# A change to a kernel

A Trainium2 kernel in Tile for eight cores. Each change is traced through the code before it is run; then its result is given, and at the end why.

## The inputs

From the reference program:

~~~python
D_MODEL = 1024
BATCH = 1
SEQ = 1024
DEPTH = 1
ATT_HEADS = 4
ATT_QK_DIM = 64
ATT_V_DIM = 2 * ATT_QK_DIM
ATT_WIDTH = ATT_HEADS * ATT_V_DIM
Q_BLOCK = 128
NEG_LOGIT = -1e30
REL_BUCKETS = 32
REL_MAX_DIST = 128
LRU_WIDTH = 512
LRU_BLOCKS = 8
LRU_BLOCK_W = LRU_WIDTH // LRU_BLOCKS
LRU_CONV = 4
LRU_C = 8.0
SC_WIDTH = 512
SC_CONV = 3
CF_WIDTH = 512
CF_CONV = 31
N_BRANCH = 4
BRANCH_WIDTH = 512
FFN_HIDDEN = -(-8 * D_MODEL // (3 * 256)) * 256
PLE_DIM = 256
EPS = 1e-6
IN_WIDTHS = (ATT_WIDTH, ATT_WIDTH, ATT_WIDTH,
             LRU_WIDTH, LRU_WIDTH,
             SC_WIDTH, SC_WIDTH, SC_WIDTH,
             CF_WIDTH, CF_WIDTH,
             N_BRANCH * D_MODEL)
IN_TOTAL = sum(IN_WIDTHS)
kernel_name = "hybrid_parallel_gated_mixers"
_first_inputs = setup_float32
_narrow_inputs = setup_float32
~~~

The reference program's inputs, by name, type and shape, before any split over the cores:

~~~text
x: bfloat16 [1, 1024, 1024]
p: bfloat16 [1, 1, 1024, 256]
rel_bias: bfloat16 [32, 4]
g_pre_mix: bfloat16 [1, 1024]
w_in: bfloat16 [1, 1024, 9216]
att_lambda: bfloat16 [1, 4, 64]
att_subnorm_g: bfloat16 [1, 128]
lru_conv_w: bfloat16 [1, 4, 512]
lru_conv_b: bfloat16 [1, 512]
lru_wa: bfloat16 [1, 8, 64, 64]
lru_ba: bfloat16 [1, 8, 64]
lru_wx: bfloat16 [1, 8, 64, 64]
lru_bx: bfloat16 [1, 8, 64]
lru_lambda: bfloat16 [1, 512]
sc_conv_w: bfloat16 [1, 3, 512]
cf_conv_w: bfloat16 [1, 31, 512]
cf_conv_b: bfloat16 [1, 512]
cf_ln_g: bfloat16 [1, 512]
cf_ln_b: bfloat16 [1, 512]
gate_b: bfloat16 [1, 4, 1024]
w_branch: bfloat16 [1, 4, 512, 1024]
w_o: bfloat16 [1, 1024, 1024]
g_post_mix: bfloat16 [1, 1024]
g_pre_ffn: bfloat16 [1, 1024]
w_ffn_in: bfloat16 [1, 1024, 5632]
w_ffn_out: bfloat16 [1, 2816, 1024]
g_post_ffn: bfloat16 [1, 1024]
w_ple_in: bfloat16 [1, 256, 1024]
g_ple: bfloat16 [1, 1024]
w_ple_gate: bfloat16 [1, 1024, 1024]
~~~

## The kernel

This version passes the check below.

~~~python
import math
from contextlib import ExitStack
import numpy as np
import concourse.bass as bass
from concourse import mybir
from concourse.libnrt import logical_to_physical_core_id
from concourse.libnrt import CoreAddress, get_dma_mask_from_physical
from concourse.masks import make_identity
A = mybir.AluOpType
AF = mybir.ActivationFunctionType
AX = mybir.AxisListType
BF = mybir.dt.bfloat16
F32 = mybir.dt.float32
GROUP = [list(range(8))]
ALL = ("core_a", "core_b", "hbm")
EPS = 1e-6
S = 1024
D = 1024
FH = 2816
EVAC = (0, 4, 1, 5, 2, 6, 3, 7)
def input_shard_spec():
    last = (None, None, ALL)
    return {
        "x": (None, ALL, None),
        "rel_bias": (None, ("core_a", "core_b")),
        "p": (None, None, ALL, None),
        "lru_conv_w": last,
        "lru_conv_b": (None, ALL),
        "lru_wa": (None, ALL, None, None),
        "lru_ba": (None, ALL, None),
        "lru_wx": (None, ALL, None, None),
        "lru_bx": (None, ALL, None),
        "lru_lambda": (None, ALL),
        "sc_conv_w": last,
        "cf_conv_w": last,
        "cf_conv_b": (None, ALL),
        "cf_ln_g": (None, ALL),
        "cf_ln_b": (None, ALL),
        "gate_b": last,
        "w_branch": (None, None, None, ALL),
    }
def bucket_table():
    m = np.arange(640)
    d = 383 - m
    n = np.maximum(d, 0)
    nf = np.maximum(n, 1).astype(np.float32)
    large = 16 + (np.log(nf / np.float32(16)) / np.float32(math.log(8.0)) * np.float32(16)).astype(np.int32)
    b = np.where(n < 16, n, np.minimum(large, 31))
    t = np.zeros((33, 640), np.float32)
    ok = d >= 0
    t[b[ok], m[ok]] += 8.0
    t[31, m[ok]] -= 8.0
    t[32, ~ok] = -1e30
    return t
def kernel(tc, ins, outs):
    nc = tc.nc
    ins = {k: v[tuple(slice(None) for _ in v.shape)] for k, v in ins.items()}
    pid = nc.partition_id()
    par_pe = nc.tensor.partition_id() % 2
    hd = pid // 2
    x = ins["x"][0]
    out = outs[0][0]
    win = ins["w_in"][0].rearrange("(k p) c -> p k c", p=128)
    table = nc.inline_tensor(bucket_table())
    def act(out, in_, func, **kw):
        return nc.scalar.activation(out=out, in_=in_, func=func, **kw)
    def stt(out, in0, scalar, in1, op0, op1, **kw):
        return nc.vector.scalar_tensor_tensor(out=out, in0=in0, scalar=scalar, in1=in1, op0=op0, op1=op1, **kw)
    def ts(out, in0, s1, op0, s2=None, op1=None, eng=None):
        e = eng or nc.vector
        if op1 is None:
            return e.tensor_scalar(out=out, in0=in0, scalar1=s1, scalar2=None, op0=op0)
        return e.tensor_scalar(out=out, in0=in0, scalar1=s1, scalar2=s2, op0=op0, op1=op1)
    def tt(out, in0, in1, op, eng=None):
        return (eng or nc.vector).tensor_tensor(out=out, in0=in0, in1=in1, op=op)
    def mm(out, lhsT, rhs, start, stop, **kw):
        return nc.tensor.matmul(out, lhsT=lhsT, rhs=rhs, start=start, stop=stop, **kw)
    PE = mybir.EngineType.PE
    KB = 1024
    with ExitStack() as top:
        cp = top.enter_context(tc.tile_pool(name="const", bufs=1))
        bp = top.enter_context(tc.tile_pool(name="big", bufs=1))
        tp = top.enter_context(tc.tile_pool(name="tmp", bufs=2))
        dp = top.enter_context(tc.tile_pool(name="dram", bufs=1, space=bass.MemoryType.DRAM))
        def at(off, shape, dt, name, **kw):
            return bp.tile(list(shape), dt, name=name, offset=off, **kw)
        xown = cp.tile([128, D], BF, name="xown")
        nc.sync.dma_start(out=xown[:], in_=x)
        ident = cp.tile([128, 128], BF, name="ident")
        make_identity(nc, ident[:])
        mhalf = cp.tile([128, 8], F32, name="mhalf")
        nc.vector.memset(mhalf[:], -0.5)
        def rsqrt(out, ss, scale, n=1, eps=EPS):
            t = tp.tile([128, n], F32, name=f"rs_t{n}")
            ts(t[:], ss, scale, A.mult, eps, A.add)
            return nc.gpsimd.tensor_tensor(out=out, in0=t[:], in1=mhalf[:, 0:n], op=A.pow)
        prm = cp.tile([45, 64], BF, name="prm")
        rows = [
            ("cf_conv_w", 31), ("lru_conv_w", 4), ("sc_conv_w", 3), ("lru_conv_b", 1), ("cf_conv_b", 1),
            ("cf_ln_g", 1), ("cf_ln_b", 1), ("lru_ba", 1), ("lru_bx", 1), ("lru_lambda", 1),
        ]
        prm2 = cp.tile([8, 128], BF, name="prm2")
        prm3 = cp.tile([21, 128], BF, name="prm3")
        tab = cp.tile([33, 640], BF, name="tab")
        rb = cp.tile([33, 1], BF, name="rb")
        nc.vector.memset(rb[:], 1.0)
        wab = cp.tile([128, 2, 128], BF, name="wab")
        nc.vector.memset(wab[:], 0.0)
        nc.scalar.dma_start(out=prm2[:], in_=ins["g_pre_mix"].rearrange("o (k p) -> (o k) p", p=128))
        nc.scalar.dma_start(out=rb[0:32, :], in_=ins["rel_bias"])
        nc.gpsimd.dma_start(out=tab[:], in_=table[:])
        r0 = 0
        idx = {}
        late = []
        for nm, n in rows:
            src = ins[nm][0] if n > 1 or nm in ("lru_ba", "lru_bx") else ins[nm]
            if r0 < 39:
                nc.gpsimd.dma_start(out=prm[r0:r0 + n, :], in_=src)
            else:
                late.append((r0, n, src))
            idx[nm] = r0
            r0 += n
        prmT = cp.tile([128, 45], F32, name="prmT")
        gpmT = cp.tile([128, 8], F32, name="gpmT")
        prm3T = cp.tile([128, 21], F32, name="prm3T")
        gate_hb = cp.tile([128, 4], F32, name="gate_hb")
        sg8 = cp.tile([128, 1], F32, name="sg8")
        nlam = cp.tile([128, 1], F32, name="nlam")
        band = cp.tile([128, 384], BF, name="band")
        hb = cp.tile([128, 8], F32, name="hb")
        alam = cp.tile([128, 4, 64], BF, name="alam")
        ebr = cp.tile([128, D], BF, name="ebr")
        MT = cp.tile([128, 8, 128], BF, name="MT")
        gpm = cp.tile([128, D], BF, name="gpm")
        gpf = cp.tile([128, D], BF, name="gpf")
        def P(nm, off=0):
            return prmT[:, idx[nm] + off:idx[nm] + off + 1]
        hT = [at((80 + 4 * a) * KB, [128, 8, 2, 128], BF, f"hT{a}") for a in range(4)]
        def H(k, h):
            return hT[k // 2][:, 4 * h:4 * h + 4, k % 2, :]
        dg2 = at(64 * KB + 1792, [128, 2, 16, 64], BF, "dg2")
        feats = {}
        gated = []
        names = ["lru_x", "lru_g", "sc_b", "sc_c", "sc_x", "cf_a", "cf_g"]
        def late_dma(**kw):
            gated.append(nc.sync.dma_start(**kw))
        def load_w(key, col, off, start=nc.sync.dma_start):
            t = at(off, [128, 8, 128], BF, f"w_{key}")
            start(out=t[:], in_=win[:, :, bass.ds(col, 128)])
            feats[key] = t
        def load_f(key):
            i = names.index(key)
            t = at((54 + i) * KB, [128, 8, 64], BF, f"w_{key}")
            gated.append(nc.sync.dma_start(out=t[:], in_=win[:, :, bass.ds(pid * 64 + 1536 + 512 * i, 64)]))
            feats[key] = t
        load_w("k", hd * 128 + 512, 48 * KB)
        load_w("q", hd * 128, 50 * KB)
        load_w("v", hd * 128 + 1024, 52 * KB)
        for r0, n, src in late:
            nc.sync.dma_start(out=prm[r0:r0 + n, :], in_=src)
        nc.sync.dma_start(out=prm3[0:4, :], in_=ins["gate_b"][0])
        nc.sync.dma_start(out=prm3[4:5, :], in_=ins["att_subnorm_g"])
        nc.sync.dma_start(out=prm3[5:13, :], in_=ins["g_pre_ffn"].rearrange("o (k p) -> (o k) p", p=128))
        nc.sync.dma_start(out=prm3[13:21, :], in_=ins["g_ple"].rearrange("o (k p) -> (o k) p", p=128))
        nc.sync.dma_start(out=alam[:].rearrange("p a b -> p (a b)"),
                          in_=ins["att_lambda"].rearrange("o a b -> o (a b)").broadcast_to([128, 256]))
        for k in ("cf_g", "cf_a", "lru_x", "lru_g"):
            load_f(k)
        for h in range(2):
            for j, nm in enumerate(("lru_wa", "lru_wx")):
                late_dma(out=wab[h * 64:(h + 1) * 64, j, h * 64:(h + 1) * 64], in_=ins[nm][0, 0])
        for k in ("sc_x", "sc_c", "sc_b"):
            load_f(k)
        cbb = cp.tile([128, 2, 64], BF, name="cbb")
        for h in range(2):
            late_dma(out=cbb[:, h, :], in_=ins["cf_conv_b"].broadcast_to([128, 64]))
        for j, b in enumerate((0, 1, 2, 3)):
            load_w(f"g{b}", pid * 128 + 5120 + 1024 * b, (96 + 2 * j) * KB, late_dma)
        wb_att = at(166 * KB, [128, 4, 128], BF, "wb_att")
        late_dma(out=wb_att[:], in_=ins["w_branch"][0, 0].rearrange("(h p) n -> p h n", p=128))
        wbs = {}
        for j, b in enumerate((1, 2, 3)):
            w = at((160 + 2 * j) * KB, [128, 8, 128], BF, f"wb{b}")
            for h in range(2):
                late_dma(
                    out=w[h * 64:(h + 1) * 64], in_=ins["w_branch"][0, b].rearrange("(r c) n -> c r n", c=64))
            wbs[b] = w
        late_dma(out=gpm[:], in_=ins["g_post_mix"].broadcast_to([128, D]))
        late_dma(out=gpf[:], in_=ins["g_post_ffn"].broadcast_to([128, D]))
        chain = []
        def wload(dst, src):
            d = nc.sync.dma_start(out=dst, in_=src)
            if len(chain) >= 3 or gated:
                tc.add_manual_dep(
                    d.ins, (chain[-3] if len(chain) >= 3 else gated[-1]).ins.name,
                    mybir.DependencyInfo(mybir.DependencyClass.Sync, mybir.DependencyReason.DATA), reason="throttle")
            chain.append(d)
        def big(src, off, name):
            k = int(src.shape[1])
            t = at(off, [128] + [int(s) for s in src.shape[1:]], BF, name)
            for a in range(0, k, 2):
                wload(t[:, a:a + 2], src[:, a:a + 2])
            return t
        wfi = ins["w_ffn_in"][0].rearrange("(k p) (two c) -> p k two c", p=128, two=2)
        def load_w1(j, off):
            cw = 512 if j < 5 else 256
            t = at(off, [128, 8, 2, cw], BF, f"w1_{j}")
            for two in range(2):
                for a in range(0, 8, 4):
                    wload(t[:, a:a + 4, two, :], wfi[:, a:a + 4, two, j * 512:j * 512 + cw])
            return t
        Y = {b: at(off * KB, [128, 8, 512], BF, f"Y{b}") for b, off in ((0, 120), (1, 128), (2, 136), (3, 144))}
        stg = cp.tile([128, 8, 16], F32, name="stg")
        ps1 = ExitStack()
        pa = ps1.enter_context(tc.tile_pool(name="psA", bufs=2, space=bass.MemoryType.PSUM))
        ps1.enter_context(tc.manual_schedule(engines={PE}))
        def mmA(shape=(128, 512), dt=F32):
            return pa.tile(list(shape), dt, name="mmA")
        def mmT(shape=(128, 512), dt=F32):
            return pa.tile(list(shape), dt, name="mmT")
        scores = ExitStack()
        psc = scores.enter_context(tc.tile_pool(name="psS", bufs=2, space=bass.MemoryType.PSUM))
        def scp_(shape=(128, 2, 512)):
            return psc.tile(list(shape), F32, name="sc")
        early = ExitStack()
        early.enter_context(tc.manual_schedule(engines={mybir.EngineType.DVE, mybir.EngineType.Activation,
                                                        mybir.EngineType.Pool}))
        def keep_clock(ps, n, w=512):
            for _ in range(n):
                mm(ps[:, 0:w], ident[:], xown[:, 0:w], True, True, skip_group_check=True)
        gather = ExitStack()
        cc = gather.enter_context(tc.collective(replica_groups=GROUP, shared_outs=[t[:] for t in hT], sems=4))
        pt2 = mmT((128, 8), BF)
        nc.tensor.transpose(pt2[:], prm2[:], ident[0:8, 0:8])
        idle = scp_((128, 512))
        keep_clock(idle, 7)
        keep_clock(idle, 1, 128)
        junk = [at((136 + h) * KB, [128, 512], BF, f"junk{h}") for h in range(2)]
        sso = [tp.tile([128, 1], F32, name=f"sso{h}") for h in range(2)]
        act(junk[0][:], xown[:, 0:512], AF.Square, accum_out=sso[0][:])
        stt(junk[1][:], xown[:, 512:1024], 1.0, xown[:, 512:1024], A.mult, A.mult, accum_out=sso[1][:])
        vo = tp.tile([128, 3], F32, name="vo")
        ts(vo[:, 0:1], sso[1][:], 1.0 / D, A.mult, EPS, A.add)
        stt(vo[:, 1:2], sso[0][:], 1.0 / D, vo[:, 0:1], A.mult, A.add)
        nc.gpsimd.tensor_tensor(out=vo[:, 2:3], in0=vo[:, 1:2], in1=mhalf[:, 0:1], op=A.pow)
        nc.vector.tensor_copy(gpmT[:], pt2[:])
        xd = cp.tile([128, 128], BF, name="xd")
        ts(xd[:], ident[:], vo[:, 2:3], A.mult)
        hown = [at(138 * KB + 512 * a, [128, 2, 128], BF, f"hown{a}") for a in range(4)]
        incs = []
        for a in range(4):
            if a:
                keep_clock(idle, 1, 128)
            for c in range(2):
                k = 2 * a + c
                pt = (mmA, mmT)[c]((128, 128))
                mm(pt[:], xown[:, k * 128:(k + 1) * 128], xd[:], True, True)
                dst, gk = hown[a][:, c, :], gpmT[:, k:k + 1]
                if c:
                    first = act(dst, pt[:], AF.Copy, scale=gk)
                else:
                    ts(dst, pt[:], gk, A.mult)
            incs.append(cc.remote_dma_broadcast_einops(
                hT[a][:].rearrange("p r k t -> p r (k t)"), hown[a][:].rearrange("p k t -> p (k t)"),
                remote_sem=cc.sems[a], repeat="R p f -> S p R f"))
        for a in range(4):
            cc.wait_inc(cc.sems[a], incs[a], acquire=[hT[a][:]])
        gather.close()
        for d in gated:
            tc.add_manual_dep(
                d.ins, first.ins.name,
                mybir.DependencyInfo(mybir.DependencyClass.Sync, mybir.DependencyReason.DATA), reason="exchange first")
        keep_clock(idle, 1)
        keep_clock(idle, 2, 128)
        rbb = at(142 * KB, [33, 128], BF, "rbb")
        nc.vector.tensor_copy(rbb[:], rb[:].broadcast_to([33, 128]))
        wv = at(140 * KB, [128, 640], BF, "wv")
        for c0, cw in ((0, 512), (512, 128)):
            pbt = mmA()
            mm(pbt[:, 0:cw], rbb[:], tab[:, c0:c0 + cw], True, True)
            nc.scalar.copy(wv[:, c0:c0 + cw], pbt[:, 0:cw])
        scr = dp.tile([128 * 640 + 640], BF, name="scr")
        nc.scalar.dma_start(out=scr[0:128 * 640].rearrange("(p f) -> p f", p=128), in_=wv[:])
        qT = at(63 * KB, [128, 512], BF, "qT")
        kT = at(61 * KB, [128, S], BF, "kT")
        V = at(64 * KB + 5888, [128, 8, 128], BF, "V")
        kps, vps = {}, {}
        def kproj(h, ks):
            if 0 in ks:
                kps[h] = mmA()
            ps = kps[h]
            for k in ks:
                mm(ps[:], feats["k"][:, k, :], H(k, h), k == 0, k == 7)
            if 7 in ks:
                nc.vector.tensor_copy(kT[:, h * 512:(h + 1) * 512], ps[:])
        def qproj(ks):
            if 0 in ks:
                kps["q"] = mmT()
            ps = kps["q"]
            for k in ks:
                v = hT[k // 2][:].rearrange("p (i two) k t -> p i two k t", two=2)
                mm(ps[:], feats["q"][:, k, :], v[:, :, bass.ds(par_pe, 1), k % 2, :], k == 0, k == 7)
            if 7 in ks:
                nc.scalar.copy(qT[:], ps[:])
        def vproj(h, ks):
            if 0 in ks:
                vps[h] = scp_()[:, 0, :].rearrange("p (j n) -> p j n", j=4) if h else mmT((128, 4, 128))[:]
            ps = vps[h]
            for j in range(4):
                for k in ks:
                    mm(ps[:, j, :], hT[k // 2][:, 4 * h + j, k % 2, :], feats["v"][:, k, :], j == 0 and k == 0, k == 7,
                       skip_group_check=True)
            if 7 in ks:
                nc.scalar.copy(V[:, h * 4:(h + 1) * 4, :], ps)
        att = {}
        sct = {}
        def qk(i):
            n = 256 * (i + 1)
            if i < 2:
                t = sct[i] = scp_()
                sc = [t[:, 0, :], t[:, 1, :]]
            else:
                sc = [scp_((128, S))[:] for _ in range(2)]
            b0 = n - 384
            for c0 in range(0, n, 512):
                cw = min(512, n - c0)
                for m in range(2):
                    mm(sc[m][:, c0:c0 + cw], qT[m * 64:(m + 1) * 64, i * 128:(i + 1) * 128],
                       kT[m * 64:(m + 1) * 64, c0:c0 + cw], True, False, skip_group_check=True)
            for c0 in range(0, n, 512):
                lo, hi = max(c0, b0, 0), min(c0 + 512, n)
                if lo >= hi:
                    continue
                for m in range(2):
                    mm(sc[m][:, lo:hi], ident[:], band[:, lo - b0:hi - b0], False, True, skip_group_check=True)
            att[i] = sc
        prs = {}
        def smax(i):
            n = 256 * (i + 1)
            sc = att[i]
            mx = tp.tile([128, 2], F32, name="mx")
            if i < 2:
                nc.vector.reduce_max(mx[:], sct[i][:, :, 0:n], axis=AX.X)
            else:
                for m in range(2):
                    nc.vector.reduce_max(mx[:, m:m + 1], sc[m][:, 0:n], axis=AX.X)
            nm = tp.tile([128, 2], F32, name="nm")
            ts(nm[:], mx[:], -0.125, A.mult)
            prs[i] = nm
        def sexp(i):
            n = 256 * (i + 1)
            sc, nm = att[i], prs[i]
            pr = []
            sm = tp.tile([128, 2], F32, name="sm")
            for m in range(2):
                pm = at((104 + 4 * m + 2 * (i % 2)) * KB, [128, S], BF, f"pm{m}_{i}")
                act(pm[:, 0:n], sc[m][:, 0:n], AF.Exp, scale=0.125, bias=nm[:, m:m + 1], accum_out=sm[:, m:m + 1])
                pr.append(pm)
            prs[i] = [pr, sm]
        def sfin(i):
            sm = prs[i][1]
            nc.vector.reciprocal(sm[:], sm[:])
            cs = [tp.tile([128, 128], BF, name=f"dm{m}") for m in range(2)]
            ts(cs[0][:], ident[:], sm[:, 0:1], A.mult)
            ts(cs[1][:], ident[:], sm[:, 1:2], A.mult, nlam[:], A.mult)
            prs[i] = [prs[i][0], cs]
        pts = {}
        def ptrans(i, engs):
            pr, cs = prs[i]
            PT = at((112 + 2 * (i % 2)) * KB, [128, 8, 128], BF, f"PT{i}")
            nch = 2 * i + 2
            for c0 in range(0, nch, 4):
                ptp = mmT((128, 4, 128))
                cn = min(4, nch - c0)
                for c in range(cn):
                    for m in range(2):
                        mm(ptp[:, c, :], pr[m][:, (c0 + c) * 128:(c0 + c + 1) * 128], cs[m][:], m == 0, m == 1)
                if engs[c0 // 4] == "v":
                    nc.vector.tensor_copy(PT[:, c0:c0 + cn, :], ptp[:, 0:cn, :])
                else:
                    nc.scalar.copy(PT[:, c0:c0 + cn, :], ptp[:, 0:cn, :])
            pts[i] = PT
        ons = {}
        yat = at(116 * KB, [128, 512], BF, "yat")
        def pv(i):
            nch = 2 * i + 2
            op = mmT((128, 128))
            for c in range(nch):
                mm(op[:], pts[i][:, c, :], V[:, c, :], c == 0, c == nch - 1)
            oj = tp.tile([128, 128], BF, name="oj")
            os_ = tp.tile([128, 1], F32, name="os_")
            act(oj[:], op[:], AF.Square, accum_out=os_[:])
            ons[i] = (op, os_)
        def norm(i):
            op, os_ = ons[i]
            orr = tp.tile([128, 1], F32, name="orr")
            rsqrt(orr[:], os_[:], 1.0 / 128)
            on = tp.tile([128, 128], BF, name="on")
            ons[i] = (op, orr, on)
        def scal(i):
            op, orr, on = ons[i]
            ts(on[:], op[:], orr[:], A.mult)
            ons[i] = on
        ots = {}
        def ot(i):
            otp = mmT((128, 128), BF)
            nc.tensor.transpose(otp[:], ons[i][:], ident[:])
            ots[i] = otp
        def scalp(i):
            ts(yat[:, i * 128:(i + 1) * 128], ots[i][:], sg8[:], A.mult)
        def proj64(key, alloc=mmA):
            ps = alloc()
            w = feats[key]
            for k in range(8):
                for h in range(2):
                    mm(ps[h * 64:(h + 1) * 64, :], w[:, k, :], H(k, h), k == 0, k == 7)
            return ps
        w2 = at(64 * KB + 13248, [128, 2, 16], F32, "w2")
        fold = at(64 * KB + 13376, [128, 64], BF, "fold")
        def pair_taps():
            nc.vector.memset(w2[:], 0.0)
            tt(fold[:], ident[:, 0:64], ident[:, 64:128], A.add)
            for h in range(2):
                own, other = slice(h * 64, h * 64 + 64), slice(64 - h * 64, 128 - h * 64)
                ts(w2[own, h, :], prmT[own, 0:31:2], 0.5, A.mult)
                ts(w2[other, h, 0:15], prmT[other, 1:30:2], 0.5, A.mult)
            for h in range(2):
                tt(dg2[:, h], fold[:].unsqueeze(1).broadcast_to([128, 16, 64]),
                   w2[:, h].unsqueeze(2).broadcast_to([128, 16, 64]), A.mult, eng=nc.gpsimd)
        def params():
            prmd = cp.tile([45, 2, 64], BF, name="prmd")
            nc.vector.tensor_copy(prmd[:, 0, :], prm[:])
            nc.vector.tensor_copy(prmd[:, 1, :], prm[:])
            pt = mmT((128, 46), BF)
            nc.tensor.transpose(pt[:, 0:45], prmd[:].rearrange("p a b -> p (a b)"), ident[0:45, 0:45])
            nc.vector.tensor_copy(prmT[:], pt[:, 0:45])
        params()
        ts(hb[:, 0:1], P("lru_ba"), 0.5, A.mult)
        ts(hb[:, 1:2], P("lru_bx"), 0.5, A.mult)
        ts(hb[:, 4:5], P("cf_ln_g"), 0.5, A.mult)
        ts(hb[:, 5:6], P("cf_ln_b"), 0.5, A.mult)
        sp = tp.tile([128, 4], F32, name="sp")
        lamv = P("lru_lambda")
        ts(sp[:, 0:1], lamv, -1.0, A.mult)
        tt(sp[:, 1:2], sp[:, 0:1], lamv, A.min)
        act(sp[:, 1:2], sp[:, 1:2], AF.Exp)
        act(sp[:, 1:2], sp[:, 1:2], AF.Ln, bias=1.0)
        ts(sp[:, 2:3], sp[:, 0:1], 0.0, A.max)
        tt(sp[:, 3:4], sp[:, 1:2], sp[:, 2:3], A.add)
        ts(hb[:, 2:3], sp[:, 3:4], 4.0, A.mult)
        ts(hb[:, 3:4], sp[:, 3:4], -4.0, A.mult)
        keep_clock(idle, 1)
        lm = at(143 * KB, [128, 2, 64], F32, "lm")
        ls = tp.tile([128, 2], F32, name="ls")
        for j in range(2):
            tt(lm[:, j], alam[:, 2 * j], alam[:, 2 * j + 1], A.mult)
        nc.vector.tensor_reduce(out=ls[:], in_=lm[:], axis=AX.X, op=A.add)
        act(ls[:], ls[:], AF.Exp)
        tt(nlam[:], ls[:, 1:2], ls[:, 0:1], A.subtract)
        ts(nlam[:], nlam[:], -0.2, A.add)
        par = pid % 2
        nc.gpsimd.dma_start(
            out=band[:],
            in_=scr[bass.ds(255 - par * 128, 128 * 639)].rearrange("(p f) -> p f", p=128)[:, 0:384],
        )
        pair_taps()
        for a in range(4):
            ks = (2 * a, 2 * a + 1)
            kproj(0, ks)
            qproj(ks)
            if a < 3:
                kproj(1, ks)
                vproj(0, ks)
                vproj(1, ks)
        kproj(1, ks)
        vproj(1, ks)
        W = [at(64 * KB + 7936 + 1088 * h, [128, 544], BF, f"W{h}") for h in range(2)]
        nc.vector.memset(W[0][0:64, 0:30], 0.0)
        nc.vector.memset(W[0][64:128, 541:544], 0.0)
        nc.vector.memset(W[1][0:64, 541:544], 0.0)
        XR = at(64 * KB + 10112, [128, 3 + 512], BF, "XR")
        nc.vector.memset(XR[0:64, 0:3], 0.0)
        qk(0)
        smax(0)
        sexp(0)
        qk(1)
        vproj(0, ks)
        smax(1)
        sexp(1)
        pt = mmT((128, 22), BF)
        nc.tensor.transpose(pt[:, 0:21], prm3[:], ident[0:21, 0:21])
        nc.vector.tensor_copy(prm3T[:], pt[:, 0:21])
        ts(sg8[:], prm3T[:, 4:5], 0.8, A.mult)
        ts(gate_hb[:], prm3T[:, 0:4], 0.5, A.mult)
        ts(prm3T[:, 13:21], prm3T[:, 13:21], 0.5 * math.sqrt(D), A.mult)
        sfin(0)
        pg_ = proj64("cf_g")
        th = tp.tile([128, 512], BF, name="th", tag="s1k", bufs=3)
        act(th[:], pg_[:], AF.Tanh, scale=0.5)
        sfin(1)
        ptrans(0, "v")
        ptrans(1, "v")
        qk(2)
        pa_ = proj64("cf_a")
        pv(0)
        pv(1)
        smax(2)
        sexp(2)
        norm(0)
        norm(1)
        stt(W[0][0:64, 30:542], th[0:64, :], 1.0, pa_[0:64, :], A.add, A.mult)
        stt(W[1][64:128, 30:542], th[64:128, :], 1.0, pa_[64:128, :], A.add, A.mult)
        scal(0)
        scal(1)
        nc.scalar.copy(W[1][64:128, 0:30], W[0][0:64, 512:542])
        nc.scalar.copy(W[0][64:128, 0:541], W[0][0:64, 1:542])
        sfin(2)
        nc.vector.tensor_copy(W[1][0:64, 0:541], W[1][64:128, 1:542])
        pl_ = proj64("lru_x")
        nc.scalar.copy(XR[:, 3:], pl_[:])
        nc.scalar.copy(XR[64:128, 0:3], XR[0:64, 512:515])
        qk(3)
        smax(3)
        ptrans(2, "aa")
        sexp(3)
        pg2 = proj64("lru_g")
        gx = tp.tile([128, 512], BF, name="gx", tag="s1k", bufs=3)
        nc.scalar.copy(gx[:], pg2[:])
        ot(0)
        ot(1)
        cvp = mmA((128, 4, 128))
        UN = at(118 * KB, [128, 8, 64], F32, "UN")
        def conv(j):
            for h in range(2):
                for t in range(16):
                    mm(cvp[:, j, h * 64:(h + 1) * 64], W[h][:, j * 128 + 2 * t:j * 128 + 2 * t + 128],
                       dg2[:, h, t, :], t == 0, t == 15)
        XC = at(64 * KB + 12224, [128, 512], BF, "XC")
        xa = [tp.tile([128, 512], F32, name=f"xa{a}", tag="s2k") for a in range(2)]
        ts(xa[0][:], XR[:, 0:512], prmT[:, 31:32], A.mult, P("lru_conv_b"), A.add)
        stt(xa[1][:], XR[:, 1:513], prmT[:, 32:33], xa[0][:], A.mult, A.add)
        conv(0)
        pv(2)
        scalp(0)
        scalp(1)
        stt(xa[0][:], XR[:, 2:514], prmT[:, 33:34], xa[1][:], A.mult, A.add)
        sfin(3)
        stt(XC[:], XR[:, 3:515], prmT[:, 34:35], xa[0][:], A.mult, A.add)
        g2 = tp.tile([128, 512], F32, name="g2", tag="s2k")
        act(g2[:], gx[:], AF.Square)
        norm(2)
        ts(g2[:], g2[:], 0.044715, A.mult, 1.0, A.add)
        tt(g2[:], g2[:], gx[:], A.mult)
        scal(2)
        gel = at(117 * KB, [128, 512], BF, "gel")
        act(gel[:], g2[:], AF.Tanh, scale=math.sqrt(2.0 / math.pi))
        conv(1)
        conv(2)
        ptrans(3, "va")
        MT3 = at(110 * KB, [128, 8, 128], BF, "MT3")
        exch = ExitStack()
        cx = exch.enter_context(
            tc.collective(replica_groups=GROUP, shared_outs=[Y[b][:] for b in range(4)] + [stg[:], MT[:], MT3[:]],
                          sems=7))
        def send(i, dst, mine):
            inc = cx.remote_dma_broadcast_einops(dst, mine, remote_sem=cx.sems[i], repeat="R p f -> S p R f")
            cx.wait_inc(cx.sems[i], inc, acquire=[dst])
        def alltoall(i, dst, src):
            inc = cx.remote_dma_broadcast_einops(
                dst[:], src[:].rearrange("p (s f) -> p s f", s=8), remote_sem=cx.sems[i],
                rearrange="R p S f -> S p R f")
            cx.wait_inc(cx.sems[i], inc, acquire=[dst[:]])
        stt(gel[:], gel[:], 1.0, gx[:], A.add, A.mult)
        conv(3)
        ot(2)
        scalp(2)
        pv(3)
        scores.close()
        pgp = ps1.enter_context(
            tc.tile_pool(name="psG", bufs=4, space=bass.MemoryType.PSUM, reuse_waits="tile"))
        def mmG(shape=(128, 512), dt=F32):
            return pgp.tile(list(shape), dt, name="mmG")
        CX = at(64 * KB + 11168, [128, 2 + 512], BF, "CX")
        nc.vector.memset(CX[0:64, 0:2], 0.0)
        tt(UN[:].rearrange("p (j h) c -> p j h c", h=2), cvp[:].rearrange("p j (h c) -> p j h c", h=2),
           cbb[:].unsqueeze(1).broadcast_to([128, 4, 2, 64]), A.add)
        norm(3)
        rp = mmG()
        mm(rp[:], wab[:, 0, :], XC[:], True, True)
        ip = mmG()
        mm(ip[:], wab[:, 1, :], XC[:], True, True)
        thr = at(167 * KB, [128, 512], F32, "thr")
        act(thr[:], rp[:], AF.Tanh, scale=0.5, bias=hb[:, 0:1])
        sq = tp.tile([128, 8, 64], F32, name="sq", tag="s2k")
        act(sq[:], UN[:], AF.Square)
        st = cp.tile([128, 2, 8], F32, name="st")
        nc.vector.tensor_reduce(out=st[:, 0, :], in_=UN[:], axis=AX.X, op=A.add)
        scal(3)
        nc.vector.tensor_reduce(out=st[:, 1, :], in_=sq[:], axis=AX.X, op=A.add)
        send(4, stg[:], st[:].rearrange("p a b -> p (a b)"))
        thi = at(169 * KB, [128, 512], F32, "thi")
        act(thi[:], ip[:], AF.Tanh, scale=0.5, bias=hb[:, 1:2])
        tq = at(171 * KB, [128, 512], F32, "tq")
        act(tq[:], thr[:], AF.Tanh, scale=hb[:, 2:3], bias=hb[:, 2:3])
        av = at(173 * KB, [128, 512], F32, "av")
        act(av[:], thr[:], AF.Exp, scale=hb[:, 3:4], bias=hb[:, 3:4])
        a2 = tp.tile([128, 512], F32, name="a2", tag="s2k")
        stt(thi[:], thi[:], 1.0, XC[:], A.add, A.mult)
        tt(a2[:], av[:], av[:], A.mult)
        stt(tq[:], a2[:], 1.0, tq[:], A.add, A.mult)
        px_ = proj64("sc_x", mmG)
        ot(3)
        scalp(3)
        send(0, Y[0][:], yat[:])
        cxs = tp.tile([128, 512], BF, name="cxs", tag="s1k", bufs=3)
        nc.scalar.copy(cxs[:], px_[:])
        pc_ = proj64("sc_c", mmG)
        tt(CX[:, 2:], pc_[:], cxs[:], A.mult)
        nc.scalar.copy(CX[64:128, 0:2], CX[0:64, 512:514])
        pb_ = proj64("sc_b", mmG)
        scb = tp.tile([128, 512], BF, name="scb", tag="s1k", bufs=3)
        nc.scalar.copy(scb[:], pb_[:])
        wo = big(ins["w_o"][0].rearrange("(k p) c -> p k c", p=128), 0, "wo")
        w1 = [load_w1(j, off * KB) for j, off in enumerate((16, 32))]
        pn = at(108 * KB, [128, 256], BF, "pn")
        wload(pn[:], ins["p"][0, 0])
        wpi = at(104 * KB, [128, 2, D], BF, "wpi")
        wload(wpi[:], ins["w_ple_in"][0].rearrange("(k p) c -> p k c", p=128))
        tot = tp.tile([128, 16], F32, name="tot")
        nc.vector.tensor_reduce(out=tot[:], in_=stg[:].rearrange("p r f -> p f r"), axis=AX.X, op=A.add)
        mean = tp.tile([128, 8], F32, name="mean")
        ts(mean[:], tot[:, 0:8], 1.0 / 512, A.mult)
        m2 = tp.tile([128, 8], F32, name="m2")
        tt(m2[:], mean[:], mean[:], A.mult)
        var = tp.tile([128, 8], F32, name="var")
        stt(var[:], tot[:, 8:16], 1.0 / 512, m2[:], A.mult, A.subtract)
        rsd = tp.tile([128, 8], F32, name="rsd")
        ts(var[:], var[:], 0.0, A.max)
        rsqrt(rsd[:], var[:], 1.0, n=8)
        UC = tp.tile([128, 8, 64], F32, name="UC", tag="s2k")
        tt(UC[:], UN[:], mean[:].unsqueeze(2).broadcast_to([128, 8, 64]), A.subtract)
        UB = tp.tile([128, 8, 64], BF, name="UB", tag="s1k", bufs=3)
        tt(UB[:], UC[:], rsd[:].unsqueeze(2).broadcast_to([128, 8, 64]), A.mult)
        mu_ = tp.tile([128, 512], F32, name="mu_", tag="s2k")
        act(mu_[:], tq[:], AF.Sqrt, scale=0.25)
        tt(thi[:], thi[:], mu_[:], A.mult)
        hs = at(175 * KB, [128, 512], F32, "hs")
        car = cp.tile([128, 1], F32, name="car")
        nc.vector.tensor_tensor_scan(out=hs[0:64, :], data0=av[0:64, :], data1=thi[0:64, :], initial=0.0,
                                     op0=A.mult, op1=A.add)
        nc.vector.tensor_copy(car[64:128, :], hs[0:64, 511:512])
        nc.vector.tensor_tensor_scan(out=hs[64:128, :], data0=av[64:128, :], data1=thi[64:128, :],
                                     initial=car[64:128, :], op0=A.mult, op1=A.add)
        ylru = at(177 * KB, [128, 512], BF, "ylru")
        stt(ylru[:], hs[:], 0.5, gel[:], A.mult, A.mult)
        send(1, Y[1][:], ylru[:])
        GT = at(152 * KB, [128, 4, S], BF, "GT")
        def gate(b, hs=(0, 1)):
            for h in hs:
                ps = mmG()
                for k in range(8):
                    mm(ps[:], feats[f"g{b}"][:, k, :], H(k, h), k == 0, k == 7)
                act(GT[:, b, h * 512:(h + 1) * 512], ps[:], AF.Tanh, scale=0.5, bias=gate_hb[:, b:b + 1])
        M = at(175 * KB, [128, S], BF, "M")
        M3 = at(173 * KB, [128, S], BF, "M3")
        macc = [at(off * KB, [128, 512], F32, f"macc{h}") for h, off in ((0, 167), (1, 171))]
        def branch(b, bi):
            pss = [mmA(), mmA()] if bi % 2 else [mmT(), mmT()]
            if b:
                for r in range(8):
                    for h in range(2):
                        mm(pss[h][:], wbs[b][h * 64:(h + 1) * 64, r, :], Y[b][h * 64:(h + 1) * 64, r, :],
                           r == 0, r == 7)
            else:
                for h in range(2):
                    ov = pss[h][:].rearrange("p (i two f) -> p i two f", two=2, f=128)
                    for r in range(8):
                        mm(ov[:, :, r % 2, :], wb_att[:, r // 2, :],
                           Y[0][:, r, h * 256:(h + 1) * 256].rearrange("p (i f) -> p i f", f=128),
                           r == 0, r >= 6, skip_group_check=True)
            tbs = []
            for h in range(2):
                g = GT[:, b, h * 512:(h + 1) * 512]
                if bi == 0:
                    stt(macc[h][:], g, 1.0, pss[h][:], A.add, A.mult)
                elif bi == 3:
                    stt(M3[:, h * 512:(h + 1) * 512], g, 1.0, pss[h][:], A.add, A.mult)
                else:
                    tb_ = tp.tile([128, 512], F32, name="tb_", tag="s2k")
                    stt(tb_[:], g, 1.0, pss[h][:], A.add, A.mult)
                    tbs.append(tb_)
            for h, tb_ in enumerate(tbs):
                dst = M[:, h * 512:(h + 1) * 512] if bi == 2 else macc[h][:]
                tt(dst, macc[h][:], tb_[:], A.add)
        gate(0)
        ysc = at(178 * KB, [128, 512], BF, "ysc")
        sa = [tp.tile([128, 512], F32, name=f"sa{a}", tag="s2k") for a in range(2)]
        ts(sa[0][:], CX[:, 0:512], prmT[:, 35:36], A.mult)
        stt(sa[1][:], CX[:, 1:513], prmT[:, 36:37], sa[0][:], A.mult, A.add)
        stt(sa[0][:], CX[:, 2:514], prmT[:, 37:38], sa[1][:], A.mult, A.add)
        tt(ysc[:], sa[0][:], scb[:], A.mult)
        send(2, Y[2][:], ysc[:])
        up_ = mmG((128, 4, 128), BF)
        for j in range(4):
            nc.tensor.transpose(up_[:, j, :], UB[:, 2 * j:2 * j + 2, :].rearrange("p a b -> p (a b)"), ident[:])
        gate(1)
        upf = up_[:].rearrange("p a b -> p (a b)")
        th2 = tp.tile([128, 512], BF, name="th2", tag="s1k", bufs=3)
        act(th2[:], upf, AF.Tanh, scale=hb[:, 4:5], bias=hb[:, 5:6])
        s2 = tp.tile([128, 512], BF, name="s2", tag="s1k", bufs=3)
        ts(s2[:], upf, hb[:, 4:5], A.mult, hb[:, 5:6], A.add)
        ycf = at(179 * KB, [128, 512], BF, "ycf")
        stt(ycf[:], th2[:], 1.0, s2[:], A.add, A.mult)
        send(3, Y[3][:], ycf[:])
        pT = at(109 * KB, [128, 2, 128], BF, "pT")
        ptt = mmG((128, 2, 128), BF)
        for c in range(2):
            nc.tensor.transpose(ptt[:, c, :], pn[:, c * 128:(c + 1) * 128], ident[:])
        nc.vector.tensor_copy(pT[:], ptt[:])
        branch(0, 0)
        gate(2)
        branch(1, 1)
        gate(3, (0,))
        branch(2, 2)
        alltoall(5, MT, M)
        gate(3, (1,))
        branch(3, 3)
        alltoall(6, MT3, M3)
        exch.close()
        seen = cp.tile([128, 1], BF, name="seen")
        arrived = nc.gpsimd.tensor_copy(seen[:], MT3[:, 0, 0:1])
        early.close()
        for h in range(2):
            ps = mmG()
            for k in range(2):
                mm(ps[:], pT[:, k, :], wpi[:, k, h * 512:(h + 1) * 512], k == 0, k == 1)
            act(ebr[:, h * 512:(h + 1) * 512], ps[:], AF.Copy, scale=0.5)
        ps1.close()
        w1 += [load_w1(j + 2, off * KB) for j, off in enumerate((48, 64))]
        pb = top.enter_context(
            tc.tile_pool(name="psB", bufs=6, space=bass.MemoryType.PSUM, reuse_waits="tile"))
        top.enter_context(tc.manual_schedule(engines={PE}))
        def bank(shape=(128, 512), dt=F32):
            return pb.tile(list(shape), dt, name="mmB")
        def acc(h):
            return pb.tile([128, 512], F32, name=f"acc{h}", bufs=1)
        def sl(h):
            return slice(h * 512, (h + 1) * 512)
        def transpose_base(base):
            psts = []
            for c0 in range(0, 8, 4):
                pst = bank((128, 4, 128))
                for c in range(4):
                    k = c0 + c
                    mm(pst[:, c, :], base[:, k * 128:(k + 1) * 128], ident[:], c == 0, False, skip_group_check=True)
                psts.append(pst)
            return psts
        def residual_T(dst, psts, upd, dr, gcol, between=()):
            for c0 in range(0, 8, 4):
                pst = psts[c0 // 4]
                for c in range(4):
                    k = c0 + c
                    mm(pst[:, c, :], upd[:, k * 128:(k + 1) * 128], dr[:], False, c == 3, skip_group_check=True)
                for c in range(4):
                    k = c0 + c
                    gk = prm3T[:, gcol + k:gcol + k + 1]
                    if c0:
                        act(dst[:, k, :], pst[:, c, :], AF.Copy, scale=gk)
                    else:
                        if c < len(between):
                            between[c]()
                        ts(dst[:, k, :], pst[:, c, :], gk, A.mult)
        def square_sum(src):
            o = tp.tile([128, 1], F32, name="sqs", bufs=4)
            j = tp.tile([128, 512], BF, name="j2", tag="s1k", bufs=3)
            act(j[:], src, AF.Square, accum_out=o[:])
            return o
        def dot(a, b):
            o = tp.tile([128, 1], F32, name="dots", bufs=4)
            j = tp.tile([128, 512], BF, name="j2", tag="s1k", bufs=3)
            stt(j[:], a, 1.0, b, A.mult, A.mult, accum_out=o[:])
            return o
        def small(name, n=1):
            return cp.tile([128, n], F32, name=name)
        base1 = transpose_base(xown)
        Yp = [acc(h) for h in range(2)]
        yg = at(167 * KB, [128, D], BF, "yg")
        q1 = []
        for h in range(2):
            for r in range(8):
                mm(Yp[h][:], MT[:, r, :], wo[:, r, sl(h)], r == 0, False)
        gated = len(chain)
        for h in range(2):
            for r in range(8):
                mm(Yp[h][:], MT3[:, r, :], wo[:, r, sl(h)], False, r == 7)
            q1.append(square_sum(Yp[h][:]))
        w1 += [load_w1(j + 2, off * KB) for j, off in ((2, 80), (3, 96))]
        wfo = ins["w_ffn_out"][0].rearrange("(k p) c -> p k c", p=128)
        wf2 = [big(wfo[:, 0:8], 104 * KB, "wf2a"), big(wfo[:, 8:16], 120 * KB, "wf2b")]
        wf2.append(big(wfo[:, 16:22], 0, "wf2c"))
        wpg = big(ins["w_ple_gate"][0].rearrange("(k p) c -> p k c", p=128), 136 * KB, "wpg")
        for d in chain[gated:gated + 3]:
            tc.add_manual_dep(
                d.ins, arrived.ins.name,
                mybir.DependencyInfo(mybir.DependencyClass.Sync, mybir.DependencyReason.DATA), reason="exchange first")
        idle2 = bank()
        keep_clock(idle2, 6)
        v1 = small("v1", 2)
        ts(v1[:, 0:1], q1[0][:], 1.0 / D, A.mult, 4 * EPS, A.add)
        tt(yg[:, sl(0)], Yp[0][:], gpm[:, sl(0)], A.mult)
        stt(v1[:, 1:2], q1[1][:], 1.0 / D, v1[:, 0:1], A.mult, A.add)
        r1 = small("r1")
        nc.gpsimd.tensor_tensor(out=r1[:], in0=v1[:, 1:2], in1=mhalf[:, 0:1], op=A.pow)
        tt(yg[:, sl(1)], Yp[1][:], gpm[:, sl(1)], A.mult)
        h2T = at(169 * KB, [128, 8, 128], BF, "h2T")
        dr1 = tp.tile([128, 128], BF, name="dr")
        ts(dr1[:], ident[:], r1[:], A.mult)
        residual_T(h2T, base1, yg, dr1, 5)
        x1 = at(160 * KB, [128, D], F32, "x1")
        x1b = at(164 * KB, [128, D], BF, "x1b")
        for h in range(2):
            stt(x1[:, sl(h)], yg[:, sl(h)], r1[:], xown[:, sl(h)], A.mult, A.add)
        q2 = [square_sum(x1[:, sl(h)]) for h in range(2)]
        ss1 = small("ss1")
        tt(ss1[:], q2[0][:], q2[1][:], A.add)
        nc.vector.tensor_copy(x1b[:], x1[:])
        r2 = small("r2", 4)
        rsqrt(r2[:, 0:1], ss1[:], 1.0 / D)
        ts(r2[:, 1:2], r2[:, 0:1], 0.5, A.mult)
        tt(r2[:, 2:3], r2[:, 0:1], r2[:, 1:2], A.mult)
        tt(r2[:, 3:4], r2[:, 2:3], r2[:, 2:3], A.mult)
        ts(r2[:, 3:4], r2[:, 3:4], 1.0 / D, A.mult)
        AT = at(152 * KB, [128, 22, 128], BF, "AT")
        acs = {}
        def ffn_in(j):
            cw = 512 if j < 5 else 256
            pgt = bank()
            for k in EVAC:
                mm(pgt[:, 0:cw], h2T[:, k, :], w1[j][:, k, 0, :], k == 0, k == 7)
            put = bank()
            for k in range(8):
                mm(put[:, 0:cw], h2T[:, k, :], w1[j][:, k, 1, :], k == 0, k == 7)
            th = tp.tile([128, 512], F32, name="fth", tag="s2k")
            act(th[:, 0:cw], pgt[:, 0:cw], AF.Tanh, scale=r2[:, 1:2])
            t1 = at((171 + 2 * (j % 2)) * KB, [128, 512], F32, f"ft1_{j}")
            stt(t1[:, 0:cw], th[:, 0:cw], 1.0, pgt[:, 0:cw], A.add, A.mult)
            ac = at((175 + j % 2) * KB, [128, 512], BF, f"fac{j}")
            tt(ac[:, 0:cw], t1[:, 0:cw], put[:, 0:cw], A.mult)
            acs[j] = ac
        def ffn_t(j):
            cw = 512 if j < 5 else 256
            ptt = bank((128, 4, 128), BF)
            for c in range(cw // 128):
                nc.tensor.transpose(ptt[:, c, :], acs[j][:, c * 128:(c + 1) * 128], ident[:])
            nc.scalar.copy(AT[:, j * 4:j * 4 + cw // 128, :], ptt[:, 0:cw // 128, :])
        Fp = [acc(h) for h in range(2)]
        def ffn_out(h, ks):
            for k in ks:
                mm(Fp[h][:], AT[:, k, :], wf2[k // 8][:, k % 8, sl(h)], k == 0, k == 21)
        for j in range(6):
            ffn_in(j)
            if j:
                ffn_t(j - 1)
        ffn_out(0, range(0, 14))
        ffn_t(5)
        ffn_out(0, range(14, 22))
        base2 = transpose_base(x1b)
        ffn_out(1, range(22))
        idle3 = bank()
        keep_clock(idle3, 6)
        fg = at(48 * KB, [128, D], BF, "fg")
        top.enter_context(tc.manual_schedule(engines={mybir.EngineType.DVE, mybir.EngineType.Activation}))
        v2 = small("v2", 2)
        qf = [square_sum(Fp[0][:])]
        ts(v2[:, 0:1], qf[0][:], r2[:, 3:4], A.mult, EPS, A.add)
        tt(fg[:, sl(0)], Fp[0][:], gpf[:, sl(0)], A.mult)
        d2 = [dot(fg[:, sl(0)], x1[:, sl(0)])]
        qg = [square_sum(fg[:, sl(0)])]
        dd = small("dd")
        ts(dd[:], d2[0][:], 2.0, A.mult)
        sse = small("sse")
        ts(sse[:], ss1[:], D * EPS, A.add)
        qf.append(square_sum(Fp[1][:]))
        stt(v2[:, 1:2], qf[1][:], r2[:, 3:4], v2[:, 0:1], A.mult, A.add)
        rp2 = small("rp2")
        nc.gpsimd.tensor_tensor(out=rp2[:], in0=v2[:, 1:2], in1=mhalf[:, 0:1], op=A.pow)
        tt(fg[:, sl(1)], Fp[1][:], gpf[:, sl(1)], A.mult)
        dr2 = tp.tile([128, 128], BF, name="dr")
        ts(dr2[:], ident[:], rp2[:], A.mult, r2[:, 2:3], A.mult)
        d2.append(dot(fg[:, sl(1)], x1[:, sl(1)]))
        qg.append(square_sum(fg[:, sl(1)]))
        rf = small("rf")
        tt(rf[:], rp2[:], r2[:, 2:3], A.mult)
        v3 = small("v3", 4)
        r3 = small("r3")
        chain3 = [
            lambda: stt(v3[:, 0:1], d2[1][:], 2.0, dd[:], A.mult, A.add),
            lambda: stt(v3[:, 1:2], qg[1][:], qg[0][:], rf[:], A.add, A.mult),
            lambda: stt(v3[:, 2:3], v3[:, 1:2], v3[:, 0:1], rf[:], A.add, A.mult),
            lambda: ts(v3[:, 3:4], v3[:, 2:3], sse[:], A.add, D * EPS, A.max),
        ]
        h3T = at(50 * KB, [128, 8, 128], BF, "h3T")
        residual_T(h3T, base2, fg, dr2, 13, chain3)
        nc.gpsimd.tensor_tensor(out=r3[:], in0=v3[:, 3:4], in1=mhalf[:, 0:1], op=A.pow)
        x2 = at(52 * KB, [128, D], F32, "x2")
        cols = [slice(a, b) for a, b in ((0, 256), (256, 512), (512, 768), (768, 1024))]
        og = [at(16 * KB + 16 * c.start, [128, 8, c.stop - c.start], BF, f"og{q}") for q, c in enumerate(cols)]
        own = [at(56 * KB + 2 * c.start, [128, c.stop - c.start], BF, f"own{q}") for q, c in enumerate(cols)]
        for q, qs in enumerate(cols):
            cw = qs.stop - qs.start
            pz = bank()
            for k in EVAC:
                mm(pz[:, 0:cw], h3T[:, k, :], wpg[:, k, qs], k == 0, k == 7)
            stt(x2[:, qs], fg[:, qs], rf[:], x1[:, qs], A.mult, A.add)
            th = tp.tile([128, 512], F32, name="fth", tag="s2k")
            act(th[:, 0:cw], pz[:, 0:cw], AF.Tanh, scale=r3[:])
            t1 = at((171 + 2 * (q % 2)) * KB, [128, 256], F32, f"gt1_{q}")
            stt(t1[:, 0:cw], th[:, 0:cw], 1.0, ebr[:, qs], A.add, A.mult)
            tt(own[q][:], t1[:, 0:cw], x2[:, qs], A.add)
        with tc.collective(replica_groups=GROUP, shared_outs=[o[:] for o in og], sems=4,
                           alternate_barrier_sems=True) as cc:
            for arm in tc.SwitchCoreId([mybir.EngineType.Pool], n=128):
                rank = arm.logical % 8
                if rank:
                    root = logical_to_physical_core_id(arm.logical - rank, arm.node_id_4)
                    to = CoreAddress.from_physical(root)
                    mask = get_dma_mask_from_physical(arm.pa.phys, root)
                    for q in range(4):
                        cc.remote_dma(og[q][:, rank, :], own[q][:], remote_sem=cc.sems[q], pid=to.pnc,
                                      routing_id=to.rid, dma_engine_mask=mask)
                else:
                    cc.wait_entry_barrier(synchronizes=[])
                    n = 0
                    for r in range(1, 8):
                        peer = logical_to_physical_core_id(arm.logical + r, arm.node_id_4)
                        n += bin(get_dma_mask_from_physical(peer, arm.pa.phys)).count("1")
                    for q in range(4):
                        cc.wait_inc(cc.sems[q], n, acquire=[og[q][:]])
        o3 = out.rearrange("(t p) d -> p t d", p=128)
        with tc.If(pid == 0):
            for q in range(4):
                qs = cols[q]
                nc.sync.dma_start(out=o3[:, 0, qs], in_=own[q][:])
                nc.sync.dma_start(out=o3[:, 1:8, qs], in_=og[q][:, 1:8, :])
~~~

## The check

Each version is built for the chip and then run in the instruction-level simulator with its race detector on. The run must end, and the outputs must be finite and agree with the reference within bounds. A version can fail by a data race, a semaphore race, a deadlock, NaN or inf, wrong values, a read of memory that it has not written, or a refusal by the build. The simulator fills memory that was never written with NaN and refuses most reads of bytes that still belong to an earlier tile. Tile gives a tile its slot at its first write; tiles of one tag take their slots in the order in which the code first writes them, while other ready work may be reordered; a deadlock over slots is found when the kernel is built.

## Change 1, to the kernel above

~~~diff
--- before.py
+++ after.py
@@ -114,7 +114,7 @@
         late = []
         for nm, n in rows:
             src = ins[nm][0] if n > 1 or nm in ("lru_ba", "lru_bx") else ins[nm]
-            if r0 < 39:
+            if r0 < 38:
                 nc.gpsimd.dma_start(out=prm[r0:r0 + n, :], in_=src)
             else:
                 late.append((r0, n, src))
@@ -230,11 +230,11 @@
                 mm(ps[:, 0:w], ident[:], xown[:, 0:w], True, True, skip_group_check=True)
         gather = ExitStack()
         cc = gather.enter_context(tc.collective(replica_groups=GROUP, shared_outs=[t[:] for t in hT], sems=4))
+        idle = scp_((128, 512))
+        mm(idle[:], ident[:], xown[:, bass.ds(par_pe * 512, 512)], True, True, skip_group_check=True)
         pt2 = mmT((128, 8), BF)
         nc.tensor.transpose(pt2[:], prm2[:], ident[0:8, 0:8])
-        idle = scp_((128, 512))
-        keep_clock(idle, 7)
-        keep_clock(idle, 1, 128)
+        keep_clock(idle, 5)
         junk = [at((136 + h) * KB, [128, 512], BF, f"junk{h}") for h in range(2)]
         sso = [tp.tile([128, 1], F32, name=f"sso{h}") for h in range(2)]
         act(junk[0][:], xown[:, 0:512], AF.Square, accum_out=sso[0][:])
@@ -434,36 +434,37 @@
             pt = mmT((128, 46), BF)
             nc.tensor.transpose(pt[:, 0:45], prmd[:].rearrange("p a b -> p (a b)"), ident[0:45, 0:45])
             nc.vector.tensor_copy(prmT[:], pt[:, 0:45])
-        params()
-        ts(hb[:, 0:1], P("lru_ba"), 0.5, A.mult)
-        ts(hb[:, 1:2], P("lru_bx"), 0.5, A.mult)
-        ts(hb[:, 4:5], P("cf_ln_g"), 0.5, A.mult)
-        ts(hb[:, 5:6], P("cf_ln_b"), 0.5, A.mult)
-        sp = tp.tile([128, 4], F32, name="sp")
-        lamv = P("lru_lambda")
-        ts(sp[:, 0:1], lamv, -1.0, A.mult)
-        tt(sp[:, 1:2], sp[:, 0:1], lamv, A.min)
-        act(sp[:, 1:2], sp[:, 1:2], AF.Exp)
-        act(sp[:, 1:2], sp[:, 1:2], AF.Ln, bias=1.0)
-        ts(sp[:, 2:3], sp[:, 0:1], 0.0, A.max)
-        tt(sp[:, 3:4], sp[:, 1:2], sp[:, 2:3], A.add)
-        ts(hb[:, 2:3], sp[:, 3:4], 4.0, A.mult)
-        ts(hb[:, 3:4], sp[:, 3:4], -4.0, A.mult)
+        def constants():
+            params()
+            ts(hb[:, 0:1], P("lru_ba"), 0.5, A.mult)
+            ts(hb[:, 1:2], P("lru_bx"), 0.5, A.mult)
+            ts(hb[:, 4:5], P("cf_ln_g"), 0.5, A.mult)
+            ts(hb[:, 5:6], P("cf_ln_b"), 0.5, A.mult)
+            sp = tp.tile([128, 4], F32, name="sp")
+            lamv = P("lru_lambda")
+            ts(sp[:, 0:1], lamv, -1.0, A.mult)
+            tt(sp[:, 1:2], sp[:, 0:1], lamv, A.min)
+            act(sp[:, 1:2], sp[:, 1:2], AF.Exp)
+            act(sp[:, 1:2], sp[:, 1:2], AF.Ln, bias=1.0)
+            ts(sp[:, 2:3], sp[:, 0:1], 0.0, A.max)
+            tt(sp[:, 3:4], sp[:, 1:2], sp[:, 2:3], A.add)
+            ts(hb[:, 2:3], sp[:, 3:4], 4.0, A.mult)
+            ts(hb[:, 3:4], sp[:, 3:4], -4.0, A.mult)
+            lm = at(143 * KB, [128, 2, 64], F32, "lm")
+            ls = tp.tile([128, 2], F32, name="ls")
+            for j in range(2):
+                tt(lm[:, j], alam[:, 2 * j], alam[:, 2 * j + 1], A.mult)
+            nc.vector.tensor_reduce(out=ls[:], in_=lm[:], axis=AX.X, op=A.add)
+            act(ls[:], ls[:], AF.Exp)
+            tt(nlam[:], ls[:, 1:2], ls[:, 0:1], A.subtract)
+            ts(nlam[:], nlam[:], -0.2, A.add)
+            par = pid % 2
+            nc.gpsimd.dma_start(
+                out=band[:],
+                in_=scr[bass.ds(255 - par * 128, 128 * 639)].rearrange("(p f) -> p f", p=128)[:, 0:384],
+            )
+            pair_taps()
         keep_clock(idle, 1)
-        lm = at(143 * KB, [128, 2, 64], F32, "lm")
-        ls = tp.tile([128, 2], F32, name="ls")
-        for j in range(2):
-            tt(lm[:, j], alam[:, 2 * j], alam[:, 2 * j + 1], A.mult)
-        nc.vector.tensor_reduce(out=ls[:], in_=lm[:], axis=AX.X, op=A.add)
-        act(ls[:], ls[:], AF.Exp)
-        tt(nlam[:], ls[:, 1:2], ls[:, 0:1], A.subtract)
-        ts(nlam[:], nlam[:], -0.2, A.add)
-        par = pid % 2
-        nc.gpsimd.dma_start(
-            out=band[:],
-            in_=scr[bass.ds(255 - par * 128, 128 * 639)].rearrange("(p f) -> p f", p=128)[:, 0:384],
-        )
-        pair_taps()
         for a in range(4):
             ks = (2 * a, 2 * a + 1)
             kproj(0, ks)
@@ -472,6 +473,8 @@
                 kproj(1, ks)
                 vproj(0, ks)
                 vproj(1, ks)
+            if a == 0:
+                constants()
         kproj(1, ks)
         vproj(1, ks)
         W = [at(64 * KB + 7936 + 1088 * h, [128, 544], BF, f"W{h}") for h in range(2)]
~~~

### Trace

1. The diff, hunk by hunk.
- Hunk 1: `if r0 < 39:` becomes `if r0 < 38:`. It touches which queue loads a row of `prm`, and the length of `late`.
- Hunk 2: `idle = scp_((128, 512))` moves ahead of `pt2`. A new matmul into `idle` reads `xown[:, bass.ds(par_pe * 512, 512)]`. `keep_clock(idle, 7)` plus one narrow call become `keep_clock(idle, 5)`. It touches PSUM tags `sc` and `mmT`.
- Hunk 3: the block from `params()` to `pair_taps()` becomes a function `constants()`, and `keep_clock(idle, 1)` now stands before the projection loop. It touches `prmT`, `hb`, `sp`, `lm`, `ls`, `nlam`, `band`, `w2`, `fold`, `dg2`, and one `mmT` tile.
- Hunk 4: `if a == 0: constants()` is added inside the loop `for a in range(4)`, after the projections of that trip.

2. Hunk 1, by hand. The rows start at: `cf_conv_w` 0, `lru_conv_w` 31, `sc_conv_w` 35, `lru_conv_b` 38, `cf_conv_b` 39, then `cf_ln_g` 40, `cf_ln_b` 41, `lru_ba` 42, `lru_bx` 43, `lru_lambda` 44. Only `lru_conv_b`, at 38, changes side. `late.append((r0, n, src))` carries (38, 1, src), and `nc.sync.dma_start(out=prm[r0:r0 + n, :], in_=src)` writes row 38 before `params()` reads `prm`. `idx[nm] = r0` stays outside the branch, so `P("lru_conv_b")` still names column 38. The set of written rows is still 0 to 44, and nothing is left unwritten.

3. Hunk 2, the new operand. Is the offset legal? `par_pe = nc.tensor.partition_id() % 2` is 0 or 1, so the columns are 0..511 or 512..1023 of `xown`, which is [128, 1024] in SBUF. The output is 512 fp32, one bank of 2 KiB, which the Trainium skill's PSUM page gives as the limit of one matmul. The operands are bf16 from SBUF, and `xown` and `ident` are both written earlier in the code. `start=True, stop=True` overwrites, and the value of `idle` is read by nobody. The run-time value is on the tensor engine, as in `bass.ds(par_pe, 1)` of `qproj`. This closes.

4. Hunk 2, the slots of tag `sc`. The pool has `bufs=2`. The first tile written is `idle`, the second is `vps[1]` at a = 0, and the third is `sct[0]` in `qk(0)`. The third needs `idle` or `vps[1]` free. The last use of `idle` is `keep_clock(idle, 1)`, now before the loop and so before `qk(0)` on the PE queue. `constants()` contains no use of `idle`. This tag closes.

5. Hunk 2, `pt2`. It now follows the matmul into `idle`, in program order on the PE. It takes the first `mmT` slot, and `nc.vector.tensor_copy(gpmT[:], pt2[:])` reads it later. The four `mmT` tiles of the `hown` loop each have a reader straight after them, so they rotate through two slots. No `mmT` tile remains open at the start of the projection loop.

6. Hunk 3, names. `constants` reads `hb`, `alam`, `nlam`, `band`, `scr`, `pid`, all bound before the loop. `P` is defined, and `pair_taps` is defined above. `sp`, `lm`, `ls` and `par` become locals; the printed later lines use `ls` or `par` nowhere (the later `pid` uses are direct). `lm` at 143 KB takes 512 bytes there, at the same offset as before the change, so no new overlap appears.

7. Hunk 4, tag `mmT`, trip a = 0. The pool is `pa`, `bufs=2`, and `ps1.enter_context(tc.manual_schedule(engines={PE}))` keeps PE in the written order. With `ks = (0, 1)`:
- `kproj(0, ks)`: `kps[0] = mmA()`, first `mmA` slot.
- `qproj(ks)`: `kps["q"] = mmT()`, first `mmT` slot.
- `kproj(1, ks)`: `kps[1] = mmA()`, second `mmA` slot.
- `vproj(0, ks)`: h is 0, so `mmT((128, 4, 128))[:]`, second `mmT` slot.
- `vproj(1, ks)`: `scp_()`, tag `sc`.
- `constants()` calls `params()`, whose `pt = mmT((128, 46), BF)` is a third `mmT` tile, first written by `nc.tensor.transpose(pt[:, 0:45], ...)`.

8. Can either of the two earlier `mmT` tiles be free by then? `kps["q"]` collects k = 0..7 over a = 0, 1, 2, 3; its evacuation `nc.scalar.copy(qT[:], ps[:])` runs only `if 7 in ks`, which is a = 3. `vps[0]` gets k = 0..5 in a = 0..2 and k = 6, 7 in the call `vproj(0, ks)` after `qk(1)`, and only then `nc.scalar.copy(V[:, h * 4:(h + 1) * 4, :], ps)`. So both slots are held until matmuls that stand after the transpose in PE order.

9. Could the order bend? The transpose must write its slot before PE issues trip a = 1, because PE is scheduled manually. It also cannot take a slot before `kps["q"]` or `vps[0]`, since tiles of one tag are first written in code order. A tile is released only after all its accessors, and those include the matmuls of trips 1 to 3. Cycle: transpose waits for the release of `kps["q"]`; that release waits for the a = 3 matmuls and the copy; those matmuls wait behind the transpose on PE.

10. Was it closed before? In the old place `params()` came before the loop: its `pt` was read by `nc.vector.tensor_copy(prmT[:], pt[:, 0:45])` and gone before `kps["q"]` and `vps[0]` needed the two slots. The next `mmT` tile, the `prm3` transpose, is written after the completion of both. So the move alone brings three simultaneously live tiles to a tag of two.

11. Remaining places. The consumers of the moved results all follow the loop: `band` in `qk(0)`, `nlam` in `sfin(0)`, `prmT` from the write of `xa[0]` on, `dg2` in `conv(0)`, `hb` after that. On DVE, Activation and Pool the moved work waits for `prm`, `alam` and `scr`, none of which depends on the projections. No further fault shows there, and bank sharing is unaffected, as each tile has its own bank.

12. Weighing. Hunks 1 and 2 close. The third `mmT` tile in trip a = 0 has no slot on any schedule, since both holders end only after later PE instructions. This is certain and independent of timing. The forecast is a deadlock over PSUM slots, found while the kernel is built.

Verdict before the run: it deadlocks (chance of passing: 2 in 100).

### Result

The version deadlocked.

~~~text
concourse.bass_interp.DeadlockException: Deadlock detected!
Tile mmT_346 (needed by I-347, InstMatmult from kernel.py::435) is waiting for a slot of tag 'mmT' (without tag= or offset=, a tile's tag is its name) of pool 'psA' (bufs=2); all of that tag's slots are held by mmT_319, mmT_325.
If the tiles on a line above must be live at the same time, raise bufs= for their tag or give some of them another tag.
Core 0, ins I-348, InstTensorCopy from kernel.py::436 deadlocked waiting for instruction I-347, InstMatmult from kernel.py::435 to complete in instruction I-348
Core 0, ins I-349, InstTensorScalarPtr from kernel.py::72 deadlocked waiting for instruction I-348, InstTensorCopy from kernel.py::436 to complete in instruction I-349
Core 0, ins I-350, InstTensorScalarPtr from kernel.py::72 deadlocked waiting for instruction I-348, InstTensorCopy from kernel.py::436 to complete in instruction I-350
Core 0, ins I-350, InstTensorScalarPtr from kernel.py::72 deadlocked waiting for instruction I-349, InstTensorScalarPtr from kernel.py::72 to start in instruction I-350
Core 0, ins I-351, InstTensorScalarPtr from kernel.py::72 deadlocked waiting for instruction I-350, InstTensorScalarPtr from kernel.py::72 to start in instruction I-351
Core 0, ins I-354, InstTensorScalarPtr from kernels/tile_own_3f3a
~~~

## Trying a fix

Steps 7 to 9 found it: `mmT_346` is the `pt` of `params()`, and the holders `mmT_319` and `mmT_325` are `kps["q"]` and `vps[0]`. The transpose needs another slot. Tag `sc` has one, because `idle` ends before the loop; both `mmA` slots are held.

~~~diff
--- before.py
+++ after.py
@@ -432,5 +432,5 @@
             nc.vector.tensor_copy(prmd[:, 0, :], prm[:])
             nc.vector.tensor_copy(prmd[:, 1, :], prm[:])
-            pt = mmT((128, 46), BF)
+            pt = psc.tile([128, 46], BF, name="sc")
             nc.tensor.transpose(pt[:, 0:45], prmd[:].rearrange("p a b -> p (a b)"), ident[0:45, 0:45])
             nc.vector.tensor_copy(prmT[:], pt[:, 0:45])
~~~

The `sc` tiles are now written in the order `idle`, `vps[1]`, `pt`, `sct[0]`, `sct[1]`. `pt` takes the slot of `idle`, and the copy into `prmT` frees it before `qk(0)` needs it. `vps[1]` is copied out after the loop, which serves `qk(1)`. No bank is added, and a bf16 tile of 92 bytes fits the two-bank slot. The remaining risk is a second fault that the build deadlock hid, such as the dynamic slice of `xown`; it looks small. Chance of passing: 92 in 100.

The patched version passed the check.

The run confirms that `pt` finds a slot on tag `sc` and that no second fault was hidden; hunks 1 and 2 passed only together with the rest, and the patched version was not run on a chip. The patch cures the fault for the check and keeps the whole change. In return `sct[0]` in `qk(0)` now waits for the copy into `prmT`. Calling `params()` before the loop would also mend it, but takes back part of the move.

## Why change 1 failed

The deciding rule is Tile's: a tile keeps its slot until its last access, and a new tile of a full tag waits for one to be released. Here `manual_schedule(engines={PE})` puts the matmuls that must come before either release behind the waiting transpose.

Before the change `params()` stood ahead of the loop, so its tile was read before `kps["q"]` and `vps[0]` were both open.

Raising `bufs=` has no room: `mmA` 2, `mmT` 2 and `sc` 2 × 2 banks already make 8.

On a chip. The build stops while the instructions are being ordered, so no program exists and nothing reaches a chip.

The trace in hindsight. Steps 7 to 9 decided it and hold: they count the open tiles on a two-slot tag through trip a = 0 and find both releases behind the transpose on PE. Step 2 holds too: the row starts are 0, 31, 35 and 38 to 44, and only row 38 changes queue. Steps 2 to 6 and 11 found no second fault, and the pass of the patched version, which keeps those hunks, agrees with them. Step 4's count for `sc` already shows the free slot: `idle` has its last use before the loop.

To carry over. When a block that allocates a PSUM tile is moved into a loop of accumulations on a manually ordered engine, list which tiles of its tag are still open at the new place and where their last matmul and evacuation stand; if the release of every slot needs an instruction that this engine issues only after the new tile's first write, the build deadlocks.
